# Hybrid RWKV and windowed-attention block with a gated convolution feed-forward network

A Trainium2 kernel in Tile, and a series of changes to it. Each change is traced through the code, then its result is given.

`mix_phase` computes the recurrent and attention branches and leaves their result in the DRAM tile `oT`; `ffn_phase` then applies the output projection, the norms and a gated convolutional feed-forward network. `FFN.run` walks groups of up to 512 prompt columns, the last with 64 sample columns more, and for each pair of hidden blocks issues `hidden` and then `project` for the pair before. Between the `hidden` calls it issues steps of `mixed` for the next group, which write `x2` and `xn` in DRAM; the first group's two units are interleaved before the loop. In `FFN`, TensorE multiplies split fp32r parts into PSUM tags `o` and `z` of four banks each, ScalarE and VectorE drain them, and DMAs on the sync and scalar queues move data. Slots of each tag are granted in first-write order and released after a tile's last accessor, and the framework inserts every semaphore wait.

## The inputs

The reference program's inputs, by name, type and shape:

~~~text
x_prompt: float32 [1, 2048, 1024]
x_sample: float32 [8, 8, 1024]
cache_k_win: float32 [1, 8, 128, 2, 64]
cache_v_win: float32 [1, 8, 128, 2, 64]
state_shift: float32 [1, 8, 1696]
state_wkv: float32 [1, 8, 8, 64, 64]
state_conv: float32 [1, 8, 2, 2816]
g_pre_mix: float32 [1, 1024]
w_in: float32 [1, 1024, 2464]
attn_sinks: float32 [1, 8]
mu_shift: float32 [1, 1696]
w0: float32 [1, 512]
w_decay_up: float32 [1, 32, 512]
a0: float32 [1, 512]
w_a_up: float32 [1, 32, 512]
w_g_up: float32 [1, 96, 512]
k_k: float32 [1, 512]
k_a: float32 [1, 512]
r_k: float32 [1, 8, 64]
gn_w: float32 [1, 512]
gn_b: float32 [1, 512]
w_out: float32 [1, 1024, 1024]
g_post_mix: float32 [1, 1024]
g_pre_ffn: float32 [1, 1024]
w_ffn_in: float32 [1, 1024, 5632]
conv_w: float32 [1, 3, 2816]
conv_b: float32 [1, 2816]
w_ffn_out: float32 [1, 2816, 1024]
g_post_ffn: float32 [1, 1024]
~~~

## The kernel

This version passes the check below. Parts that the changes do not touch are left out, as marked.

~~~python
import math
from contextlib import ExitStack
import numpy as np
import concourse.bass as bass
import concourse.tile as tile
from concourse import mybir
F32 = mybir.dt.float32
F32R = mybir.dt.float32r
I32 = mybir.dt.int32
AF = mybir.ActivationFunctionType
ALU = mybir.AluOpType
AX = mybir.AxisListType
PSUM = bass.MemoryType.PSUM
DRAM = bass.MemoryType.DRAM
D = 1024
KT = 8
HD = 64
NH = 8
WIN = 128
DB = 8
DS = 8
NS = DB * DS
FF = 2816
NF = FF // 128
DSH = 1696
RMS_EPS = 1e-6
GN_EPS = 64e-5
T = 256
CH = 64
NC_ = T // CH
TW = T + NS
NB = T // 128
CDEC = math.exp(-0.5)
NEG = -1e30
UW, GW = 288, 512 + NS
XB, WB, XT = 10, 7, 3
V_MU, V_W0, V_A0, V_KK, V_KA, V_RK, V_GW, V_GB, V_GPRE = 0, 14, 18, 22, 26, 30, 34, 38, 42
NV = 50
def newton(v, out, src, scale, eps, tmp):
    x, t = tmp
    v.tensor_scalar(out=x, in0=src, scalar1=scale, scalar2=eps, op0=ALU.mult, op1=ALU.add)
    v.tensor_scalar(out=out.bitcast(I32), in0=x.bitcast(I32), scalar1=1, scalar2=None, op0=ALU.arith_shift_right)
    v.tensor_scalar(out=out.bitcast(I32), in0=out.bitcast(I32), scalar1=-1.0, scalar2=float(0x5F3759DF), op0=ALU.mult, op1=ALU.add)
    for _ in range(3):
        v.tensor_tensor(out=t, in0=out, in1=out, op=ALU.mult)
        v.scalar_tensor_tensor(out=t, in0=t, scalar=-0.5, in1=x, op0=ALU.mult, op1=ALU.mult)
        v.scalar_tensor_tensor(out=out, in0=t, scalar=1.5, in1=out, op0=ALU.add, op1=ALU.mult)
def rsqrt(nc, pool, out, src, scale, eps, n, p, tag="nr"):
    newton(nc.vector, out, src, scale, eps, [pool.tile([128, 8], F32, tag=tag, name=f"nr{i}", bufs=2)[:p, :n] for i in range(2)])
def units(n):
    m = (n + UW - 1) // UW
    return [(i * (n // m), n // m) for i in range(m)]
class Seg:
    BUFS = {"k": 4}
    SHARED = {"v", "bv", "e", "arbk"}
    def __init__(self, c0, n, nb, nl, cl, sfx, scanm, prev, nxt):
        self.c0, self.n, self.nb, self.nl, self.cl, self.sfx = c0, n, nb, nl, cl, sfx
        self.scanm, self.prev, self.next = scanm, prev, nxt
class Mixer:
    def __init__(self, tc, nc, a, seq, oT, pools):
        self.tc, self.nc, self.a, self.seq, self.oT = tc, nc, a, seq, oT
        self.cp, self.sp, self.pp, self.dp = pools
        self.ip = self.sp
        self.gps = ExitStack()
        self.gp = self.gps.enter_context(tc.tile_pool(name="gp", bufs=2))
        self.banks = {}
        self.k_prev = None
        self.v_prev = None
        self.consts()
    def t2(self, name, w=512, p=128, dt=F32, tag="t2", bufs=None):
        t = self.sp.tile([128, w], dt, tag=tag, name=name, **({"bufs": bufs} if bufs else {}))
        return t if p == 128 else t[:p]
    def b4(self, shape, name, tag):
        return self.sp.tile(shape, F32, tag=tag, name=name, bufs={"G": 4, "s": 2, "Gs": 1, "st": 4, "um": 1}[tag])
    def ps(self, name, tag="wk"):
        tag = self.banks.get(tag, tag)
        return self.pp.tile([128, 512], F32, tag=tag, name=name, bufs={"gm": 2, "in": 1, "at": 2, "wk": 2, "py": 1}[tag])
    def rsqrt(self, out, src, scale, eps, n, p=128, tag="nr"):
        rsqrt(self.nc, self.sp, out, src, scale, eps, n, p, tag)
    def consts(self):
        nc, cp, a = self.nc, self.cp, self.a
        for n, shape in (("vec", [128, NV]), ("ident", [128, 128]), ("ones", [128, 128])):
            t = cp.tile(shape, F32, name=n)
# ... lines 84 to 87 left out
        self.omu = cp.tile([128, 14], F32, name="omu")
        v.tensor_scalar(out=self.omu, in0=vec[:, V_MU:V_MU + 14], scalar1=-1.0, scalar2=1.0, op0=ALU.mult, op1=ALU.add)
        self.hw0 = cp.tile([128, 4], F32, name="hw0")
        v.tensor_scalar(out=self.hw0, in0=vec[:, V_W0:V_W0 + 4], scalar1=0.5, scalar2=None, op0=ALU.mult)
        self.ha0 = cp.tile([128, 4], F32, name="ha0")
        v.tensor_scalar(out=self.ha0, in0=vec[:, V_A0:V_A0 + 4], scalar1=0.5, scalar2=None, op0=ALU.mult)
        self.hka = cp.tile([128, 4], F32, name="hka")
        v.tensor_scalar(out=self.hka, in0=vec[:, V_KA:V_KA + 4], scalar1=0.5, scalar2=None, op0=ALU.mult)
        self.oka = cp.tile([128, 4], F32, name="oka")
        v.tensor_scalar(out=self.oka, in0=vec[:, V_KA:V_KA + 4], scalar1=-0.5, scalar2=1.0, op0=ALU.mult, op1=ALU.add)
        self.scanm = cp.tile([128, TW], F32, name="scanm")
# ... lines 99 to 101 left out
        self.carry = cp.tile([128, 14, 1], F32, name="carry")
        nc.gpsimd.memset(self.carry, 0.0)
        self.nshift = cp.tile([128, 14, 8], F32, name="nshift")
        nc.gpsimd.memset(self.nshift, 0.0)
        self.S = []
        for i in range(2):
            s = cp.tile([128, 4, 128], F32, name=f"S{i}")
# ... lines 109 to 111 left out
    def more_consts(self):
        nc, cp, a = self.nc, self.cp, self.a
        for n, shape in (("sel", [128, 32]), ("blockones", [128, 128]),
                         ("wkmask", [128, 128]), ("amask", [128, 256]), ("sink", [128, 8]), ("g_up", [96, 512]),
                         ("smask", [128, 128]), ("samask", [128, 160]), ("ssink", [128, 2]), ("sshift", [128, 14, 8])):
            t = cp.tile(shape, F32, name=n)
            nc.sync.dma_start(out=t, in_=a[n])
            setattr(self, n, t)
    def stacks(self):
# ... lines 121 to 126 left out
        for j in range(2):
            w = cp.tile([96, 512], F32R, name=f"lw{j}")
# ... lines 129 to 135 left out
        self.sel2 = cp.tile([40, 512], F32R, name="sel2")
        self.d2 = cp.tile([40, TW], F32R, name="d2")
# ... lines 138 to 141 left out
    def stack(self, t, s, j):
        nc = self.nc
        x = self.sp.tile([96, s.n], F32R, tag=f"ls{j}" + s.sfx, name="ls", bufs=1)
        q, o = slice(32 * j, 32 * j + 32), slice(32 - 32 * j, 64 - 32 * j)
        nc.scalar.copy(out=x[q], in_=t[q])
        nc.vector.tensor_copy(out=x[64:96], in_=t[q])
        nc.vector.tensor_tensor(out=x[o], in0=t[q], in1=x[q].bitcast(F32), op=ALU.subtract)
        return x
    def vcol(self, base, i, p=128):
        return self.vec[:p, base + i:base + i + 1]
    def prep_x(self, t0, n, c0):
# ... lines 153 to 155 left out
        ss = sp.tile([128, 4], F32, tag="ss", name="ss", bufs=2)
# ... lines 157 to 163 left out
        rs = sp.tile([128, 4], F32, tag="rs", name="rs", bufs=2)
        self.rsqrt(rs[:w, :nt], ss[:w, :nt], 1.0 / D, RMS_EPS, nt, w)
        pb = self.ps("rb_ps", "in")
        for i in range(nt):
            dg = sp.tile([128, 128], F32, tag="dg", name="dg", bufs=1)
# ... lines 169 to 179 left out
    def gemm(self, src, m):
# ... lines 181 to 184 left out
        for k0 in (0, KT // 2):
            w = gp.tile([128, KT // 2, 128], F32, tag="w", name="w", bufs=3)
            nc.sync.dma_start(out=w[:, :, :m], in_=src[:, k0:k0 + KT // 2, :])
            wh = gp.tile([128, KT // 2, 128], F32R, tag="wh", name="wh", bufs=3)
            nc.scalar.copy(out=wh[:, :, :m], in_=w[:, :, :m])
            wl = gp.tile([128, KT // 2, 128], F32R, tag="wl", name="wl", bufs=3)
# ... lines 191 to 201 left out
    def f(self, s, tag, name, bufs):
        own = s.sfx and tag not in Seg.SHARED
        return self.sp.tile([128, s.n], F32, tag=tag + s.sfx if own else tag, name=name + s.sfx, bufs=Seg.BUFS.get(tag, 1) if own else bufs)
    def shift(self, i, pss, tag, bufs):
# ... lines 206 to 208 left out
        for s, ps in zip(self.segs, pss):
            r3 = lambda t: t.rearrange("p (b l) -> p b l", l=s.nl)
            out = self.f(s, tag, tag, bufs)
            h = sp.tile([128, s.nb, s.nl + 1], F32, tag="h" + s.sfx, name="h", bufs=2)[:m]
# ... lines 213 to 221 left out
    def rwkv_inputs(self):
# ... lines 223 to 229 left out
        for s, t in zip(segs, sg):
# ... lines 231 to 233 left out
            s.EC = self.sp.tile([128, s.n // s.cl, 4], F32, tag="ec" + s.sfx, name="ec", bufs=2)
# ... lines 235 to 255 left out
    def pair_inputs(self, s, p, k, r, vt):
# ... lines 257 to 269 left out
        e1 = sp.tile([128, n // s.cl, s.cl + 1], F32, tag="e1" + s.sfx, name="e1", bufs=2)
# ... lines 271 to 274 left out
        ar = sp.tile([128, n // 64, 128], F32, tag="arbk", name="ar", bufs=16)
        bk = sp.tile([128, n // 64, 128], F32, tag="arbk", name="bk", bufs=16)
# ... lines 277 to 296 left out
    def scores(self, G, ars, bks, mask):
        nc = self.nc
        pe, po = self.ps("sc_e"), self.ps("sc_o")
        for p in range(4):
            nc.tensor.matmul(pe[:, 128 * p:128 * p + 128], bks[p][0:64], ars[p][0:64], start=True, stop=True)
            nc.tensor.matmul(po[:, 128 * p:128 * p + 128], bks[p][64:128], ars[p][64:128], start=True, stop=True)
        m = mask.unsqueeze(1).to_broadcast([128, 4, 128])
        Gv = G.rearrange("p (q e) t -> p e q t", e=2)
        for i, ps in enumerate((pe, po)):
            nc.vector.tensor_tensor(out=Gv[:, i], in0=ps.rearrange("p (q t) -> p q t", t=128), in1=m, op=ALU.mult)
        return G
    def invert(self, Gs, steps):
# ... lines 309 to 312 left out
        dg = self.dp.tile([128, 1024], F32, tag="dg", name="dgr")
# ... lines 314 to 319 left out
        gb = self.ip.tile([128, 32, 32], F32, tag="iv", name="gb", bufs=3)
        nc.sync.dma_start(out=gb[:nb], in_=dg[:nb, :].rearrange("q (s t) -> q s t", t=32))
        tt = self.ip.tile([128, 32, 32], F32, tag="iv", name="tt", bufs=3)
        tmp = self.ip.tile([128, 32, 32], F32, tag="iv", name="tmp", bufs=3)
# ... lines 324 to 337 left out
        dx = self.dp.tile([128, 1024], F32, tag="dx", name="dxr")
        nc.sync.dma_start(out=dx[:nb, :], in_=xx[:nb].rearrange("q s t -> q (s t)"))
        if full:
            dt = self.dp.tile([128, 1024], F32, tag="dt", name="dtr")
            nc.scalar.dma_start(out=dt[:nb, :], in_=tt[:nb].rearrange("q s t -> q (s t)"))
        for c, G in enumerate(Gs):
# ... lines 344 to 347 left out
            if full:
                zt = sp.tile([64, 256], F32, tag="zt", name="zt", bufs=2)
# ... lines 350 to 360 left out
    def bk_tok(self, bks, name):
        nc = self.nc
        ps = self.ps("bkt")
        for p in range(4):
            nc.tensor.transpose(ps[:, 128 * p:128 * p + 128], bks[p], self.ident)
        t = self.t2(name, tag="bkt", bufs=2)
        nc.scalar.copy(out=t, in_=ps)
        return t
# ... lines 369 to 384 left out
    def outputs(self, py, G, uv, state):
        nc = self.nc
        hq = [slice(64 * h, 64 * h + 64) for h in range(NH)]
        for p in range(4):
            for i, (l, r) in enumerate(state(p)):
                nc.tensor.matmul(py[:, 128 * p:128 * p + 128], l, r, start=p == 0 and i == 0, stop=False)
        for h in range(NH):
            nc.tensor.matmul(py[:, hq[h]], G[:, h, 64:128], uv[:, hq[h]], start=False, stop=h == NH - 1)
    def chain(self, s, Gs):
        nc, sp, v = self.nc, self.sp, self.nc.vector
        AR, BK, V, EC = s.AR, s.BK, s.V, s.EC
# ... lines 396 to 400 left out
        for c in range(NC_):
# ... lines 402 to 415 left out
            se = sp.tile([128, 4, 64], F32, tag="se", name="se", bufs=1)
# ... lines 417 to 432 left out
    def groupnorm(self, y, w=128):
        nc, sp, v = self.nc, self.sp, self.nc.vector
        y3 = y[:w].rearrange("q (h d) -> q h d", d=HD)
        st = sp.tile([128, 8], F32, tag="st", name="st", bufs=4)[:w]
# ... lines 437 to 441 left out
        var = sp.tile([128, 8], F32, tag="st", name="var", bufs=4)[:w]
        v.tensor_reduce(out=var, in_=sq.rearrange("q (h d) -> q h d", d=HD), op=ALU.add, axis=AX.X)
        rs = sp.tile([128, 8], F32, tag="st", name="rsg", bufs=4)[:w]
        self.rsqrt(rs, var, 1.0 / HD, GN_EPS, 8, w, "nrg")
        v.tensor_tensor(out=y3, in0=y3, in1=rs.unsqueeze(2).to_broadcast([w, 8, HD]), op=ALU.mult)
    def finish(self, ys, s, t0):
        nc, v = self.nc, self.nc.vector
        n, BV, sg = s.n, s.BV, s.sg
# ... lines 450 to 464 left out
    def qkv(self, g):
        nc, sp, a, v = self.nc, self.sp, self.a, self.nc.vector
        segs = self.segs
        for s in segs:
# ... lines 469 to 472 left out
            s.q = sp.tile([128, 4, s.n], F32, tag="q" + s.sfx, name="q", bufs=1)
# ... lines 474 to 485 left out
        for s, ps in zip(segs, self.gemm(a["w_all"][17], 128)):
# ... lines 487 to 489 left out
            s.vts = sp.tile([w, s.n // w, 128], F32, tag="vt" + s.sfx, name="vts", bufs=1 if s.sfx else 2)
# ... lines 491 to 494 left out
    def softmax(self, s, w, sink, nh, kw):
        nc, sp, v = self.nc, self.sp, self.nc.vector
        small = lambda n: sp.tile([128, 8], F32, tag="sm", name=n, bufs=10)[:w, :nh]
# ... lines 498 to 564 left out
    def sample_attend(self, sg):
# ... lines 566 to 570 left out
        qs = sp.tile([128, DB, 4, DS], F32, tag="bkt", name="qs", bufs=2)
# ... lines 572 to 574 left out
        for hb in range(2):
            s = sp.tile([128, 2, 192], F32, tag="rhs", name="ssc", bufs=2)
            for kv in range(2):
                q_ = slice(64 * kv, 64 * kv + 64)
                pk = self.ps("ssc", "at")
                for b in range(4):
                    nc.tensor.matmul(pk[32 * b:32 * b + 32, 0:128], qs[q_, 4 * hb + b].rearrange("p g l -> p (g l)"), kc[q_, 4 * hb + b, :],
                                     start=True, stop=True)
                nc.tensor.matmul(pk[:, 128:192], qs[q_, 4 * hb:4 * hb + 4].rearrange("p b g l -> p (b g l)"), kx[q_],
                                 start=True, stop=True)
                v.scalar_tensor_tensor(out=s[:, kv, 0:128], in0=pk[:, 0:128], scalar=0.125, in1=self.samask[:, 0:128], op0=ALU.mult, op1=ALU.add)
                m0 = 128 + 32 * hb
                v.memset(s[:, kv, 128:192], NEG)
                v.scalar_tensor_tensor(out=s[:, kv, m0:m0 + 32], in0=pk[:, m0:m0 + 32], scalar=0.125, in1=self.samask[:, 128:160],
                                       op0=ALU.mult, op1=ALU.add)
            self.softmax(s, 128, self.ssink, 2, 192)
            po = self.ps("spo", "at")
            for kv in range(2):
                pt = self.ps("spt", "at")
                nc.tensor.transpose(pt[:, 0:128], s[:, kv, 0:128], self.ident)
                nc.tensor.transpose(pt[0:64, 128:256], s[:, kv, 128:192], self.ident)
                pT = self.t2("spT", tag="y", bufs=1)
                nc.scalar.copy(out=pT[:, 0:128], in_=pt[:, 0:128])
                nc.scalar.copy(out=pT[0:64, 128:256], in_=pt[0:64, 128:256])
                q_ = slice(64 * kv, 64 * kv + 64)
                nc.tensor.matmul(po[q_, 0:128], vnew[:, q_], pT[0:64, 128:256], start=True, stop=False)
                for b in range(4):
                    nc.tensor.matmul(po[q_, 32 * b:32 * b + 32], vc[:, 4 * hb + b, q_], pT[:, 32 * b:32 * b + 32], start=False, stop=b == 3)
            nc.scalar.copy(out=o.rearrange("p (g b l) -> p b g l", g=4, l=DS)[:, 4 * hb:4 * hb + 4],
                           in_=po[:, 0:128].rearrange("p (b g l) -> p b g l", g=4, l=DS))
        nc.sync.dma_start(out=self.oT[0:4, :, self.seq:self.seq + NS].rearrange("j p t -> p j t"),
                          in_=o.rearrange("p (j t) -> p j t", t=NS))
    def sample_rwkv(self, s):
        nc, sp, a, v = self.nc, self.sp, self.a, self.nc.vector
        hh = [slice(0, 64), slice(64, 128)]
        SAR, SBK, V, SEC = [t[:, 0, :] for t in s.AR], [t[:, 0, :] for t in s.BK], s.V, s.EC
        G = s.G
        pv = self.ps("svt")
        for p in range(4):
            nc.tensor.transpose(pv[:64, 128 * p:128 * p + 128], V[p], self.ident)
        uv = self.t2("uvs", tag="bkt", bufs=2)
        nc.scalar.copy(out=uv[64:128], in_=pv[0:64])
        bkt = self.bk_tok(SBK, "bkts")
        bm = self.t2("bm", tag="bm", bufs=1).rearrange("q (b t) -> q b t", t=64)
        nc.scalar.dma_start(out=bm, in_=a["bmask"])
        sts = []
        for p in range(4):
            st = self.b4([128, DB, 128], "st0", "st")
            nc.gpsimd.memset(st, 0.0)
            for q in hh:
                nc.sync.dma_start(out=st[q, :, q], in_=a["s0T"][p, q])
            sts.append(st)
        def masked(x):
            def state(p):
                am = sp.tile([128, DB, 64], F32, tag="rhs", name="am", bufs=2)
                nc.gpsimd.tensor_tensor(out=am, in0=SAR[p][:, x:x + 64].unsqueeze(1).to_broadcast([128, DB, 64]), in1=bm, op=ALU.mult)
                return [(am[:, b, :], sts[p][:, b, :]) for b in range(DB)]
            return state
# ... lines 633 to 635 left out
        y = self.t2("ysm", tag="y", bufs=1)
        nc.scalar.copy(out=y[0:64], in_=py[0:64])
        rm = sp.tile([128, DB], F32, tag="rm", name="rm", bufs=1)
        nc.scalar.dma_start(out=rm, in_=a["rowm2"])
        for p in range(4):
            um = self.b4([128, DB, 128], "um", "um")
            nc.gpsimd.tensor_tensor(out=um, in0=uv[:, 128 * p:128 * p + 128].unsqueeze(1).to_broadcast([128, DB, 128]),
                            in1=rm.unsqueeze(2).to_broadcast([128, DB, 128]), op=ALU.mult)
            st = sts[p]
            sn = sp.tile([128, DB, 64], F32, tag="rhs", name="sn", bufs=2)
            for hb in range(2):
                pS = self.ps("spS")
                nc.tensor.matmul(pS, bkt[:, 128 * p:128 * p + 128], um[:, 4 * hb:4 * hb + 4].rearrange("q b d -> q (b d)"),
                                 start=True, stop=True)
                p4 = pS.rearrange("q (b d) -> q b d", d=128)
                for q in hh:
                    v.tensor_tensor(out=sn[q, 4 * hb:4 * hb + 4], in0=p4[q, :, q], in1=st[q, 4 * hb:4 * hb + 4, q], op=ALU.add)
            nc.gpsimd.tensor_tensor(out=sn, in0=sn, in1=SEC[:, :, p].unsqueeze(2).to_broadcast([128, DB, 64]), op=ALU.mult)
            nc.sync.dma_start(out=a["o_wkv_s"][p], in_=sn)
        self.groupnorm(y, NS)
        self.finish([y], s, self.seq)
    def sample_place(self, on):
        self.sp, self.banks = (self.tp, {"wk": "gm", "py": "in", "at": "gm"}) if on else (self.ip, {})
    def sample_scores(self, sm):
        self.tp = self.gps.enter_context(self.tc.tile_pool(name="tp", bufs=1, reuse_waits="tile"))
        self.sample_place(True)
        sm.G = self.b4([128, NH, 128], "Gs", "Gs")
        self.scores(sm.G, [t[:, 0, :] for t in sm.AR], [t[:, 0, :] for t in sm.BK], self.smask)
        self.invert([sm.G], DS)
        self.sample_place(False)
    def sample(self, sm):
        nc, a = self.nc, self.a
        self.sample_place(True)
        self.sample_rwkv(sm)
        self.sample_attend(sm)
        pk = self.ps("pks", "at")
        nc.tensor.transpose(pk[:NS, 0:128], sm.kx, self.ident)
        ks = self.sp.tile([NS, 128], F32, tag="bm", name="ks", bufs=1)
        nc.scalar.copy(out=ks, in_=pk[:NS, 0:128])
        for new, old, t in (("o_k_s", "ck", ks), ("o_v_s", "cv", sm.vts[:, 0, :])):
            nc.sync.dma_start(out=a[new][:, 0:WIN - DS, :], in_=a[old][:, DS:, :])
            for b in range(DB):
                nc.scalar.dma_start(out=a[new][b, WIN - DS:, :], in_=t[DS * b:DS * b + DS])
        nc.scalar.dma_start(out=a["o_shift_s"], in_=self.nshift)
        self.sample_place(False)
    def start(self, g, sample):
        gp = self.gp
        pr = Seg(0, T, 1, T, CH, "", self.scanm[:, 0:T], self.carry, self.carry)
        sm = Seg(T, NS, DB, DS, DS, "_s", self.scanm[:, T:TW], self.sshift if sample else None, self.nshift)
        self.segs = [pr, sm] if sample else [pr]
        self.xhi = gp.tile([128, KT, TW], F32R, tag="xhi", name="xhi", bufs=1)
        self.xlo = gp.tile([128, KT, TW], F32R, tag="xlo", name="xlo", bufs=1)
        self.prep_x(T * g, T, 0)
        if sample:
            self.prep_x(self.seq, NS, T)
    def group(self, g, sample, last, nxt):
        nc, a = self.nc, self.a
        pr, sm = self.segs[0], self.segs[-1]
        self.rwkv_inputs()
        self.qkv(g)
        if nxt:
            self.start(*nxt)
        else:
            self.gps.close()
        if sample:
            self.sample_scores(sm)
# ... lines 702 to 710 left out
        self.finish(ys, pr, T * g)
        if last:
            nc.scalar.dma_start(out=a["o_k"], in_=pr.kx[:, T - 128:T])
            nc.scalar.dma_start(out=a["o_v"], in_=pr.vts[:, NB - 1, :])
# ... lines 715 to 717 left out
def y_rows(y, c):
    return y[64 * (c % 2):64 * (c % 2) + 64]
def mix_phase(tc, nc, a, seq, oT):
    with tc.tile_pool(name="cp", bufs=1) as cp, tc.tile_pool(name="sp", bufs=2) as sp, \
            tc.tile_pool(name="pp", bufs=2, space=PSUM) as pp, tc.tile_pool(name="dp", bufs=2, space=DRAM) as dp:
        m = Mixer(tc, nc, a, seq, oT, (cp, sp, pp, dp))
        ng = seq // T
        smp = [g == ng - 1 for g in range(ng)]
        m.start(0, smp[0])
        m.more_consts()
        m.stacks()
        for g in range(ng):
            m.group(g, smp[g], g == ng - 1, (g + 1, smp[g + 1]) if g + 1 < ng else None)
        m.gps.close()
def split_weights(nc, pool, src, bufs, parts=None):
    w = pool.tile([128, D], F32, tag="w", name="w", bufs=3)
    nc.sync.dma_start(out=w, in_=src)
    wh = pool.tile([128, D], F32R, tag="wh", name="wh", bufs=bufs)
    wl = pool.tile([128, D], F32R, tag="wl", name="wl", bufs=bufs)
    nc.scalar.copy(out=wh, in_=w)
    nc.gpsimd.tensor_tensor(out=wl, in0=w, in1=wh.bitcast(F32), op=ALU.subtract)
    return wh, wl
class FFN:
    def __init__(self, tc, nc, a, seq, oT, x2, xn, pools):
        self.tc, self.nc, self.a, self.seq, self.oT, self.x2, self.xn = tc, nc, a, seq, oT, x2, xn
        self.cp, self.sp, self.pp = pools
        cp = self.cp
        self.ones = cp.tile([128, 128], F32, name="fones")
        nc.scalar.dma_start(out=self.ones, in_=a["ones"])
        self.gT = cp.tile([128, 3 * KT], F32, name="gT")
        nc.scalar.dma_start(out=self.gT, in_=a["gT"])
        self.cw = cp.tile([128, NF, 4], F32, name="cw")
        nc.scalar.dma_start(out=self.cw, in_=a["cw"])
        self.sconv = cp.tile([128, NF, DB, 2], F32, name="sconv")
        nc.scalar.dma_start(out=self.sconv, in_=a["sconv"])
        self.nconv = cp.tile([128, NF, DB, 2], F32, name="nconv")
        self.zcar = cp.tile([128, NF, 2], F32, name="zcar")
        nc.gpsimd.memset(self.zcar, 0.0)
    def ps(self, name, tag, bufs):
        return self.pp.tile([128, 512], F32, tag=tag, name=name, bufs=bufs)
    def t(self, tag, bufs, w, dt=F32, width=UW):
        return self.sp.tile([128, width], dt, tag=tag, name=tag, bufs=bufs)[:, :w]
    def weights(self, src):
        return split_weights(self.nc, self.sp, src, WB)
    def parts(self, hi, lo, src, eng):
        self.nc.scalar.copy(out=hi, in_=src)
        eng.tensor_tensor(out=lo, in0=src, in1=hi.bitcast(F32), op=ALU.subtract)
    def square(self, acc, x, first):
        nc = self.nc
        if first:
            nc.scalar.activation(out=acc, in_=x, func=AF.Square)
        else:
            sq = self.t("sq", 2, x.shape[1])
            nc.scalar.activation(out=sq, in_=x, func=AF.Square)
            nc.gpsimd.tensor_tensor(out=acc, in0=acc, in1=sq, op=ALU.add)
    def rms(self, acc, w):
        v = self.nc.vector
        ps = self.ps("ms", "o", 4)[:, :w]
        self.nc.tensor.matmul(ps, self.ones, acc, start=True, stop=True)
        r = self.t("rb", 2, w)
        newton(v, r, ps, 1.0 / D, RMS_EPS, [self.t("nr", 2, w) for _ in range(2)])
        return r
    def mixed(self, t0, w, tag=("mx", KT, UW)):
        nc, a, v = self.nc, self.a, self.nc.vector
        hi, lo, m, st = [], [], [], {}
        def load():
            for k in range(KT):
                r = self.t("r", 3, w)
                nc.sync.dma_start(out=r, in_=self.oT[k, :, t0:t0 + w])
                hi.append(self.t("oh", KT, w, F32R)), lo.append(self.t("ol", KT, w, F32R))
                self.parts(hi[k], lo[k], r, v)
        def product(c):
            wh, wl = self.weights(a["w_out"][c])
            ps = self.ps("mx", "o", 4)[:, :w]
            for i, (u, x) in enumerate(((wh, hi), (wh, lo), (wl, hi))):
                for k in range(KT):
                    nc.tensor.matmul(ps, u[:, 128 * k:128 * k + 128], x[k], start=i == 0 and k == 0, stop=i == 2 and k == KT - 1)
            m.append(self.t(tag[0], tag[1], w, F32, tag[2]))
            nc.scalar.copy(out=m[c], in_=ps)
            if c == 0:
                st["s"] = self.t("sa", 2, w)
            self.square(st["s"], m[c], c == 0)
        def norm():
            st["r"] = self.rms(st["s"], w)
        def residual():
            st["s"] = self.t("sa", 2, w)
            for c in range(KT):
                x = self.t("xt", XT, w)
                nc.sync.dma_start(out=x, in_=a["xT"][:, c, t0:t0 + w])
                v.scalar_tensor_tensor(out=m[c], in0=m[c], scalar=self.gT[:, c:c + 1], in1=st["r"], op0=ALU.mult, op1=ALU.mult)
                v.tensor_tensor(out=m[c], in0=m[c], in1=x, op=ALU.add)
                nc.scalar.dma_start(out=self.x2[c, :, t0:t0 + w], in_=m[c])
                self.square(st["s"], m[c], c == 0)
        def store():
            for c in range(KT):
                x = self.t("xt", XT, w)
                v.scalar_tensor_tensor(out=x, in0=m[c], scalar=self.gT[:, KT + c:KT + c + 1], in1=st["r"], op0=ALU.mult, op1=ALU.mult)
                nc.scalar.dma_start(out=self.xn[c, :, t0:t0 + w], in_=x)
        two = lambda c: lambda: [product(c + i) for i in range(2)]
        rest = lambda: None
        return [load, two(0), two(2), two(4), two(6), rest, norm, residual, rest, norm, store]
    def load(self, t0, n, sample):
        nc, v = self.nc, self.nc.vector
        np_ = n - (NS if sample else 0)
        nblk = (n + 511) // 512
        blks = [(i * (n // nblk), n // nblk) for i in range(nblk)]
        xhi, xlo = [], []
        for k in range(KT):
            hi, lo = [self.t(x, XB, n, F32R, GW) for x in ("xhi", "xlo")]
            for o, w in units(n):
                r = self.t("r", 3, w)
                nc.sync.dma_start(out=r, in_=self.xn[k, :, t0 + o:t0 + o + w])
                self.parts(hi[:, o:o + w], lo[:, o:o + w], r, v)
            xhi.append(hi), xlo.append(lo)
        return t0, n, np_, blks, xhi, xlo, sample
    def project(self, grp, accs, fc, hid, w2):
        nc, v = self.nc, self.nc.vector
        for o, w in grp[3]:
            for c in range(KT):
                q = slice(128 * c, 128 * c + 128)
                ps = self.ps("pf", "o", 4)[:, :w]
                for j in range(2):
                    (hh, hl), (wh, wl) = hid[j], w2[j]
                    nc.tensor.matmul(ps, wh[:, q], hh[:, o:o + w], start=j == 0, stop=False)
                    nc.tensor.matmul(ps, wh[:, q], hl[:, o:o + w], start=False, stop=False)
                    nc.tensor.matmul(ps, wl[:, q], hh[:, o:o + w], start=False, stop=j == 1)
                acc = accs[c][:, o:o + w]
                if fc == 0:
                    v.tensor_copy(out=acc, in_=ps)
                else:
                    v.tensor_tensor(out=acc, in0=acc, in1=ps, op=ALU.add)
            if fc == NF - 2:
                for o2, w2_ in units(w):
                    self.close([x[:, o + o2:o + o2 + w2_] for x in accs], grp[0] + o + o2, w2_, grp[-1])
    def close(self, acc, t0, w, last):
        nc, a, v = self.nc, self.a, self.nc.vector
        xs = []
        def load():
            xs.append(self.t(*(("ol", KT) if last else ("xt", XT)), w))
            nc.sync.dma_start(out=xs[-1], in_=self.x2[len(xs) - 1, :, t0:t0 + w])
        for _ in range(KT if last else XT):
            load()
        s = self.t("sa", 2, w)
        for c in range(KT):
            self.square(s, acc[c], c == 0)
        r = self.rms(s, w)
        for c in range(KT):
            x = xs[c]
            v.scalar_tensor_tensor(out=acc[c], in0=acc[c], scalar=self.gT[:, 2 * KT + c:2 * KT + c + 1], in1=r, op0=ALU.mult, op1=ALU.mult)
            v.tensor_tensor(out=x, in0=x, in1=acc[c], op=ALU.add)
            nc.scalar.dma_start(out=a["y"][c, :, t0:t0 + w], in_=x)
            if len(xs) < KT:
                load()
    def run(self, groups):
        a = self.a
        todo = None
        steps = lambda t0, n, _: [s for o, w in units(n) for s in self.mixed(t0 + o, w)]
        t0, n, _ = groups[0]
        first = [s for i, (o, w) in enumerate(units(n)) for s in self.mixed(t0 + o, w, ("acc", KT, GW) if i else ("mx", KT, UW))]
        m = len(first) // 2
        for i in range(m + 5):
            for j in (i, m + i - 5):
                if i < m if j == i else j >= m:
                    first[j]()
        nxt = self.load(*groups[0])
        for gi in range(len(groups)):
            grp = nxt
            t0, n, np_, blks, xhi, xlo, sample = grp
            rest = steps(*groups[gi + 1]) if gi + 1 < len(groups) else []
            accs = None
            for fc in range(0, NF, 2):
                hid = []
                for f in range(fc, fc + 2):
                    hid.append(self.hidden(f, xhi, xlo, n, np_, blks, sample))
                    if rest:
                        rest.pop(0)()
                w2 = [self.weights(a["w2"][f]) for f in range(fc, fc + 2)]
                if todo:
                    self.project(*todo)
                if accs is None:
                    accs = [self.t("acc", KT, n, F32, GW) for _ in range(KT)]
                todo = (grp, accs, fc, hid, w2)
            if gi + 1 < len(groups):
                nxt = self.load(*groups[gi + 1])
        self.project(*todo)
    def hidden(self, f, xhi, xlo, n, np_, blks, sample):
        nc, sp, a, v = self.nc, self.sp, self.a, self.nc.vector
        pss = []
        for g in range(2):
            wh, wl = self.weights(a["w1"][f, g])
            out = []
            for o, w in blks:
                ps = self.ps("pz", "z", 4)
                for k in range(KT):
                    c = slice(128 * k, 128 * k + 128)
                    nc.tensor.matmul(ps[:, :w], wh[:, c], xhi[k][:, o:o + w], start=k == 0, stop=False)
                    nc.tensor.matmul(ps[:, :w], wh[:, c], xlo[k][:, o:o + w], start=False, stop=False)
                    nc.tensor.matmul(ps[:, :w], wl[:, c], xhi[k][:, o:o + w], start=False, stop=k == KT - 1)
                out.append(ps)
            pss.append(out)
        cw = lambda j: self.cw[:, f, j:j + 1]
        z = sp.tile([128, 580], F32, tag="zz", name="zz", bufs=2)
        c = sp.tile([128, GW], F32, tag="c", name="c", bufs=2)
        nc.gpsimd.tensor_copy(out=z[:, 0:2], in_=self.zcar[:, f, :])
        zs = None
        if sample:
            zs = sp.tile([128, DB, DS + 2], F32, tag="zs", name="zs", bufs=2)
            nc.gpsimd.tensor_copy(out=zs[:, :, 0:2], in_=self.sconv[:, f])
        for ps, (o, w) in zip(pss[0], blks):
            m = min(w, np_ - o)
            nc.scalar.copy(out=z[:, 2 + o:2 + o + m], in_=ps[:, :m])
            if m < w:
                nc.scalar.copy(out=zs[:, :, 2:], in_=ps[:, m:w].rearrange("p (b l) -> p b l", l=DS))
            nc.scalar.activation(out=c[:, o:o + w], in_=ps[:, :w], func=AF.Identity, scale=cw(2), bias=cw(3))
        for j in range(2):
            v.scalar_tensor_tensor(out=c[:, :np_], in0=z[:, j:j + np_], scalar=cw(j), in1=c[:, :np_], op0=ALU.mult, op1=ALU.add)
            if sample:
                cs = c[:, np_:n].rearrange("p (b l) -> p b l", l=DS)
                v.scalar_tensor_tensor(out=cs, in0=zs[:, :, j:j + DS], scalar=cw(j), in1=cs, op0=ALU.mult, op1=ALU.add)
        nc.gpsimd.tensor_copy(out=self.zcar[:, f, :], in_=z[:, np_:np_ + 2])
        if sample:
            nc.gpsimd.tensor_copy(out=self.nconv[:, f], in_=zs[:, :, DS:DS + 2])
        nc.scalar.activation(out=c[:, :n], in_=c[:, :n], func=AF.Silu)
        for ps, (o, w) in zip(pss[1], blks):
            v.tensor_tensor(out=c[:, o:o + w], in0=c[:, o:o + w], in1=ps[:, :w], op=ALU.mult)
        hh = sp.tile([128, GW], F32R, tag="hh", name="hh", bufs=4)
        hl = sp.tile([128, GW], F32R, tag="hl", name="hl", bufs=4)
        nc.scalar.copy(out=hh[:, :n], in_=c[:, :n])
        nc.gpsimd.tensor_tensor(out=hl[:, :n], in0=c[:, :n], in1=hh[:, :n].bitcast(F32), op=ALU.subtract)
        return hh, hl
    def finish(self):
        self.nc.scalar.dma_start(out=self.a["o_conv"], in_=self.zcar)
        self.nc.scalar.dma_start(out=self.a["o_conv_s"], in_=self.nconv)
def ffn_phase(tc, nc, a, seq, oT, x2, xn):
    with tc.tile_pool(name="cp2", bufs=1, reuse_waits="tile") as cp, tc.tile_pool(name="sp2", bufs=2, reuse_waits="tile") as sp, \
            tc.tile_pool(name="pp2", bufs=2, space=PSUM, reuse_waits="tile") as pp:
        m = FFN(tc, nc, a, seq, oT, x2, xn, (cp, sp, pp))
        starts = list(range(0, seq, 512))
        m.run([(t0, min(512, seq - t0) + (NS if t0 == starts[-1] else 0), t0 == starts[-1]) for t0 in starts])
        m.finish()
def layout(inp):
    f = lambda x: np.ascontiguousarray(x, dtype=np.float32)
    o = {}
    xp, xs = np.asarray(inp["x_prompt"])[0], np.asarray(inp["x_sample"]).reshape(NS, D)
    seq = xp.shape[0]
    x = np.concatenate([xp, xs], 0)
    n = x.shape[0]
    o["x"] = f(x)
    o["xT"] = f(x.T.reshape(KT, 128, n).transpose(1, 0, 2))
    w = np.asarray(inp["w_in"])[0]
    kt = lambda c: c.reshape(KT, 128, -1).transpose(1, 0, 2)
    rw = w[:, 768:]
    tiles = [rw[:, 512 + 128 * p:640 + 128 * p] for p in range(4)]
    tiles += [rw[:, 128 * p:128 * p + 128] for p in range(4)]
    tiles += [rw[:, 1024 + 128 * p:1152 + 128 * p] for p in range(4)]
    hq = lambda h: w[:, 64 * h:64 * h + 64]
    tiles += [np.concatenate([hq(g), hq(g + 4)], 1) for g in range(4)]
    tiles += [w[:, 512:640], w[:, 640:768]]
    o["w_all"] = f(np.stack([kt(t) for t in tiles]))
    o["w_l"] = f(kt(rw[:, 1536:]))
    def shift_tiles(v):
        v = np.asarray(v, np.float32).reshape(-1, DSH)
        out = np.zeros((14, 128, v.shape[0]), np.float32)
        for p in range(4):
            out[p] = v[:, 512 + 128 * p:640 + 128 * p].T
            out[4 + p] = v[:, 128 * p:128 * p + 128].T
            out[8 + p] = v[:, 1024 + 128 * p:1152 + 128 * p].T
        out[12, :64] = v[:, 1536:1600].T
        out[13, :96] = v[:, 1600:].T
        return out
# ... lines 988 to 996 left out
    o["ssink"] = f(np.tile(np.repeat(sink.reshape(2, 4).T, DS, axis=0), (4, 1)))
# ... lines 998 to 1013 left out
    o["sconv"] = f(np.asarray(inp["state_conv"])[0].reshape(DB, 2, NF, 128).transpose(3, 2, 0, 1))
    o["gT"] = f(np.stack([np.asarray(inp[k])[0] for k in ("g_post_mix", "g_pre_ffn", "g_post_ffn")]).reshape(3 * KT, 128).T)
    o.update(constants(seq))
    return o, seq
def constants(seq):
    o = {}
    i = np.arange(128)
    o["ident"] = np.eye(128, dtype=np.float32)
    o["ones"] = np.ones((128, 128), np.float32)
    o["blockones"] = ((i[:, None] // 64) == (i[None] // 64)).astype(np.float32)
    sel = np.zeros((128, 4, 8), np.float32)
# ... lines 1025 to 1035 left out
    l, b = i % DS, i // 32
    sa = np.zeros((128, 160), np.float32)
    sa[:, :128] = np.where(np.arange(128)[None] >= l[:, None], 0.0, NEG)
    c = np.arange(32)
    sa[:, 128:] = np.where((c[None] // DS == b[:, None]) & (c[None] % DS <= l[:, None]), 0.0, NEG)
    o["samask"] = sa
    bm = np.zeros((128, DB, 64), np.float32)
    for b in range(DB):
# ... lines 1044 to 1048 left out
    pos = np.concatenate([np.arange(seq), np.tile(4096 + np.arange(DS), DB)]).astype(np.float32)
    ang = inv[:, None] * pos[None]
    cos, sin = np.cos(ang), np.sin(ang)
    o["cosT"] = np.ascontiguousarray(np.tile(cos, (4, 1)), dtype=np.float32)
    o["sinT"] = np.ascontiguousarray(np.concatenate([-sin, sin, -sin, sin], 0), dtype=np.float32)
    return o
def out_shapes(seq):
    return {"y": (KT, 128, seq + NS), "o_k": (128, 128), "o_v": (128, 128), "o_shift": (128, 14), "o_wkv": (128, 4, 64),
            "o_conv": (128, NF, 2), "o_k_s": (DB, WIN, 128), "o_v_s": (DB, WIN, 128), "o_shift_s": (128, 14, DB),
            "o_wkv_s": (4, 128, DB, HD), "o_conv_s": (128, NF, DB, 2)}
# ... lines 1059 to 1061 left out
    def unshift(t):
        t = t.transpose(1, 0, 2)
        rows = [t[4 + p] for p in range(4)] + [t[p] for p in range(4)] + [t[8 + p] for p in range(4)] + [t[12, :64], t[13, :96]]
        return np.concatenate(rows, 0).T
# ... lines 1066 to 1079 left out
def program(tc, nc, a, seq):
    with tc.tile_pool(name="xd", bufs=1, space=DRAM) as xd:
        oT = xd.tile([KT, 128, seq + NS], F32, name="oT")
        x2 = xd.tile([KT, 128, seq + NS], F32, name="x2d")
        xn = xd.tile([KT, 128, seq + NS], F32, name="xnd")
        mix_phase(tc, nc, a, seq, oT)
        ffn_phase(tc, nc, a, seq, oT, x2, xn)
def kernel(**inputs):
    import concourse.bacc as bacc
    from concourse.bass_utils import run_bass_kernel_spmd
    arrays, seq = layout(inputs)
    nc = bacc.Bacc("TRN2", target_bir_lowering=False, num_devices=1)
    a = {n: nc.dram_tensor("in_" + n, x.shape, mybir.dt.from_np(x.dtype), kind="ExternalInput").ap() for n, x in arrays.items()}
    for n, shape in out_shapes(seq).items():
        a[n] = nc.dram_tensor("out_" + n, shape, F32, kind="ExternalOutput").ap()
    with tile.TileContext(nc) as tc:
        program(tc, nc, a, seq)
    r = run_bass_kernel_spmd(nc, [{"in_" + n: x for n, x in arrays.items()}], core_ids=[0]).results[0]
    return assemble({n: r["out_" + n] for n in out_shapes(seq)}, inputs, seq)
~~~

## The check

Each version is built for the chip and then run in the instruction-level simulator with its race detector on. The run must end, and the outputs must be finite and agree with the reference within bounds. A version can fail by a data race (a PSUM bank conflict among them), a semaphore race, a deadlock, NaN or inf, wrong values, a read of memory that it has not written, or a refusal by the build. The simulator fills memory that was never written with NaN and refuses most reads of bytes that still belong to an earlier tile. Tile gives a tile its slot at its first write; tiles of one tag take their slots in the order in which the code first writes them, while other ready work may be reordered; a deadlock over slots is found when the kernel is built.

## Change 1, to the kernel above

~~~diff
--- before.py
+++ after.py
@@ -777,7 +777,7 @@
         r = self.t("rb", 2, w)
         newton(v, r, ps, 1.0 / D, RMS_EPS, [self.t("nr", 2, w) for _ in range(2)])
         return r
-    def mixed(self, t0, w, tag=("mx", KT, UW)):
+    def mixed(self, t0, w):
         nc, a, v = self.nc, self.a, self.nc.vector
         hi, lo, m, st = [], [], [], {}
         def load():
@@ -792,7 +792,7 @@
             for i, (u, x) in enumerate(((wh, hi), (wh, lo), (wl, hi))):
                 for k in range(KT):
                     nc.tensor.matmul(ps, u[:, 128 * k:128 * k + 128], x[k], start=i == 0 and k == 0, stop=i == 2 and k == KT - 1)
-            m.append(self.t(tag[0], tag[1], w, F32, tag[2]))
+            m.append(self.t("mx", KT, w))
             nc.scalar.copy(out=m[c], in_=ps)
             if c == 0:
                 st["s"] = self.t("sa", 2, w)
@@ -814,8 +814,7 @@
                 v.scalar_tensor_tensor(out=x, in0=m[c], scalar=self.gT[:, KT + c:KT + c + 1], in1=st["r"], op0=ALU.mult, op1=ALU.mult)
                 nc.scalar.dma_start(out=self.xn[c, :, t0:t0 + w], in_=x)
         two = lambda c: lambda: [product(c + i) for i in range(2)]
-        rest = lambda: None
-        return [load, two(0), two(2), two(4), two(6), rest, norm, residual, rest, norm, store]
+        return [load, two(0), two(2), two(4), two(6), norm, residual, norm, store]
     def load(self, t0, n, sample):
         nc, v = self.nc, self.nc.vector
         np_ = n - (NS if sample else 0)
@@ -872,8 +871,7 @@
         a = self.a
         todo = None
         steps = lambda t0, n, _: [s for o, w in units(n) for s in self.mixed(t0 + o, w)]
-        t0, n, _ = groups[0]
-        first = [s for i, (o, w) in enumerate(units(n)) for s in self.mixed(t0 + o, w, ("acc", KT, GW) if i else ("mx", KT, UW))]
+        first = steps(*groups[0])
         m = len(first) // 2
         for i in range(m + 5):
             for j in (i, m + i - 5):
~~~

The change writes every unit's `mixed` products to tag `mx` with `KT` buffers and removes the empty `rest` steps, which shortens the interleaved first-group list. Two things are to be checked: whether the first unit's `store` can release its `mx` slots without waiting on the second unit's `product` calls, and whether the `ms` tile of the first unit's second `norm` gets a PSUM slot of tag `o`.

Each unit's list now has 9 steps, so `m` is 9, and `run` calls step i of the first unit and then step i - 5 of the second. At i = 6 that is `residual`, then `two(0)`; at i = 7 the last `norm`, then `two(2)`; at i = 8 `store`, then `two(4)`. The second unit's `nc.scalar.copy(out=m[c], in_=ps)` for c = 0 waits for one of 8 `mx` slots, all held by the first unit until its `store`. `store` needs that unit's own `m`, its last `norm` and `xt` slots. The `sa` tile of `residual` is written ahead of the second unit's, because i = 6 issues `residual` first. Nothing on that path waits for a second-unit product to be copied out.

Tag `o` has 4 slots. The first unit's 8 products drain into 8 `mx` slots, and `newton` drains the first `ms`. Next in tag order come second-unit products 0 and 1, then the last `ms`. The two stalled products hold 2 slots and `ms` takes the third. `store` follows, `mx` slots return, and the products drain. Later groups issue 18 steps unit by unit within 22 pops.

Verdict: it passes the check.

Result: the version passed the check.

## Change 2, on top of change 1

~~~diff
--- before.py
+++ after.py
@@ -777,7 +777,7 @@
         r = self.t("rb", 2, w)
         newton(v, r, ps, 1.0 / D, RMS_EPS, [self.t("nr", 2, w) for _ in range(2)])
         return r
-    def mixed(self, t0, w):
+    def mixed(self, t0, w, tag=("mx", KT, UW)):
         nc, a, v = self.nc, self.a, self.nc.vector
         hi, lo, m, st = [], [], [], {}
         def load():
@@ -814,7 +814,8 @@
                 v.scalar_tensor_tensor(out=x, in0=m[c], scalar=self.gT[:, KT + c:KT + c + 1], in1=st["r"], op0=ALU.mult, op1=ALU.mult)
                 nc.scalar.dma_start(out=self.xn[c, :, t0:t0 + w], in_=x)
         two = lambda c: lambda: [product(c + i) for i in range(2)]
-        return [load, two(0), two(2), two(4), two(6), norm, residual, norm, store]
+        rest = lambda: None
+        return [load, two(0), two(2), two(4), two(6), rest, norm, residual, rest, norm, store]
     def load(self, t0, n, sample):
         nc, v = self.nc, self.nc.vector
         np_ = n - (NS if sample else 0)
~~~

The change puts the two empty `rest` steps back into the list from `mixed` and adds a `tag` parameter that the body does not read. Two things are to be checked: whether the interleaving in `run` lets the first unit reach `store` before the second needs its `mx` slots, and whether the `sa` tile of the first unit's `residual` can be written in tag order.

The body still has `m.append(self.t("mx", KT, w))`, so both units share 8 `mx` slots. With the `rest` steps the list has 11 entries and `m` is 11. The first unit's last `norm` moves to i = 9 and its `store` to i = 10, while the second unit's `two(0)`, `two(2)` and `two(4)` stay at i = 6, 7 and 8. Six second-unit products are thus issued before that `norm`. Products 0 to 3 take the 4 slots of `o` and wait for `mx`; product 4 waits for `o`; the `ms` tile is queued behind product 5. Without `ms` there is no `store`, without `store` no `mx` slot returns, and without `mx` no `o` slot returns.

The `sa` order is first unit's product 0, second unit's product 0 at i = 6, first unit's `residual` at i = 7. In the version it starts from, `residual` was issued before `two(0)`. Here its `sa` follows a tile whose first write reads the second unit's `m[0]`, which has no `mx` slot. The squares for the last `norm` are blocked there as well, and the build finds a deadlock.

Verdict: it deadlocks.

Result: the version deadlocked.

~~~text
DeadlockException: Deadlock detected!
Tile zz_17599 (needed by I-17601, InstTensorCopy from kernel.py::920) is waiting for a slot of tag 'zz' (without tag= or offset=, a tile's tag is its name) of pool 'sp2' (bufs=2); all of that tag's slots are held by zz_17308, zz_17432.
Tile zs_28655 (needed by I-28656, InstTensorCopy from kernel.py::924) is waiting for a slot of tag 'zs' (without tag= or offset=, a tile's tag is its name) of pool 'sp2' (bufs=2); all of that tag's slots are held by zs_28141, zs_28276.
Tile mx_16866 (needed by I-16867, InstMatmult from kernel.py::794) is waiting for a slot of tag 'o' of pool 'pp2' (bufs=4); all of that tag's slots are held by mx_16660, mx_16695, mx_16794, mx_16830.
[cut]
~~~

## Change 3, to the kernel above

~~~diff
--- before.py
+++ after.py
@@ -795,27 +795,30 @@
             m.append(self.t(tag[0], tag[1], w, F32, tag[2]))
             nc.scalar.copy(out=m[c], in_=ps)
             if c == 0:
-                st["s"] = self.t("sa", 2, w)
+                st["s"] = self.t("sa", 3, w)
             self.square(st["s"], m[c], c == 0)
         def norm():
             st["r"] = self.rms(st["s"], w)
-        def residual():
-            st["s"] = self.t("sa", 2, w)
-            for c in range(KT):
+        def residual(c0):
+            if c0 == 0:
+                st["s"] = self.t("sa", 3, w)
+            for c in range(c0, c0 + KT // 2):
                 x = self.t("xt", XT, w)
                 nc.sync.dma_start(out=x, in_=a["xT"][:, c, t0:t0 + w])
                 v.scalar_tensor_tensor(out=m[c], in0=m[c], scalar=self.gT[:, c:c + 1], in1=st["r"], op0=ALU.mult, op1=ALU.mult)
                 v.tensor_tensor(out=m[c], in0=m[c], in1=x, op=ALU.add)
                 nc.scalar.dma_start(out=self.x2[c, :, t0:t0 + w], in_=m[c])
                 self.square(st["s"], m[c], c == 0)
-        def store():
-            for c in range(KT):
+        def store(c0):
+            for c in range(c0, c0 + KT // 2):
                 x = self.t("xt", XT, w)
                 v.scalar_tensor_tensor(out=x, in0=m[c], scalar=self.gT[:, KT + c:KT + c + 1], in1=st["r"], op0=ALU.mult, op1=ALU.mult)
                 nc.scalar.dma_start(out=self.xn[c, :, t0:t0 + w], in_=x)
-        two = lambda c: lambda: [product(c + i) for i in range(2)]
+        at = lambda f, c: lambda: f(c)
+        two = lambda c: [product(c + i) for i in range(2)]
         rest = lambda: None
-        return [load, two(0), two(2), two(4), two(6), rest, norm, residual, rest, norm, store]
+        return [load] + [at(two, c) for c in range(0, KT, 2)] + [rest, norm, at(residual, 0), at(residual, KT // 2), rest, norm,
+                                                                 at(store, 0), at(store, KT // 2)]
     def load(self, t0, n, sample):
         nc, v = self.nc, self.nc.vector
         np_ = n - (NS if sample else 0)
@@ -847,29 +850,37 @@
                 else:
                     v.tensor_tensor(out=acc, in0=acc, in1=ps, op=ALU.add)
             if fc == NF - 2:
-                for o2, w2_ in units(w):
-                    self.close([x[:, o + o2:o + o2 + w2_] for x in accs], grp[0] + o + o2, w2_, grp[-1])
+                for p, m in units(w):
+                    late = self.close([x[:, o + p:o + p + m] for x in accs], grp[0] + o + p, m, grp[-1])
+                    if grp[-1]:
+                        late()
+                    else:
+                        self.steps.insert(0, late)
     def close(self, acc, t0, w, last):
         nc, a, v = self.nc, self.a, self.nc.vector
         xs = []
         def load():
             xs.append(self.t(*(("ol", KT) if last else ("xt", XT)), w))
             nc.sync.dma_start(out=xs[-1], in_=self.x2[len(xs) - 1, :, t0:t0 + w])
-        for _ in range(KT if last else XT):
-            load()
-        s = self.t("sa", 2, w)
+        s = self.t("sa", 3, w)
         for c in range(KT):
             self.square(s, acc[c], c == 0)
-        r = self.rms(s, w)
-        for c in range(KT):
-            x = xs[c]
-            v.scalar_tensor_tensor(out=acc[c], in0=acc[c], scalar=self.gT[:, 2 * KT + c:2 * KT + c + 1], in1=r, op0=ALU.mult, op1=ALU.mult)
-            v.tensor_tensor(out=x, in0=x, in1=acc[c], op=ALU.add)
-            nc.scalar.dma_start(out=a["y"][c, :, t0:t0 + w], in_=x)
-            if len(xs) < KT:
-                load()
+        def late():
+            r = self.rms(s, w)
+            for c in range(KT):
+                if c == 0:
+                    for _ in range(KT if last else XT):
+                        load()
+                x = xs[c]
+                v.scalar_tensor_tensor(out=acc[c], in0=acc[c], scalar=self.gT[:, 2 * KT + c:2 * KT + c + 1], in1=r, op0=ALU.mult, op1=ALU.mult)
+                v.tensor_tensor(out=x, in0=x, in1=acc[c], op=ALU.add)
+                nc.scalar.dma_start(out=a["y"][c, :, t0:t0 + w], in_=x)
+                if len(xs) < KT:
+                    load()
+        return late
     def run(self, groups):
         a = self.a
+        self.steps = []
         todo = None
         steps = lambda t0, n, _: [s for o, w in units(n) for s in self.mixed(t0 + o, w)]
         t0, n, _ = groups[0]
@@ -883,23 +894,27 @@
         for gi in range(len(groups)):
             grp = nxt
             t0, n, np_, blks, xhi, xlo, sample = grp
-            rest = steps(*groups[gi + 1]) if gi + 1 < len(groups) else []
+            self.steps += steps(*groups[gi + 1]) if gi + 1 < len(groups) else []
             accs = None
             for fc in range(0, NF, 2):
                 hid = []
                 for f in range(fc, fc + 2):
                     hid.append(self.hidden(f, xhi, xlo, n, np_, blks, sample))
-                    if rest:
-                        rest.pop(0)()
+                    self.step()
                 w2 = [self.weights(a["w2"][f]) for f in range(fc, fc + 2)]
                 if todo:
                     self.project(*todo)
+                    if fc:
+                        self.step()
                 if accs is None:
                     accs = [self.t("acc", KT, n, F32, GW) for _ in range(KT)]
                 todo = (grp, accs, fc, hid, w2)
             if gi + 1 < len(groups):
                 nxt = self.load(*groups[gi + 1])
         self.project(*todo)
+    def step(self):
+        if self.steps:
+            self.steps.pop(0)()
     def hidden(self, f, xhi, xlo, n, np_, blks, sample):
         nc, sp, a, v = self.nc, self.sp, self.a, self.nc.vector
         pss = []
~~~

The change splits `residual` and `store` into halves, gives `sa` three buffers, and queues the later part of `close` in `self.steps` for non-last groups. Two things are to be checked: whether every queued `late` is issued before `project` writes the next group's `acc` tiles, and whether all `mixed` steps of the next group are popped before `self.load` reads its columns of `xn`.

A group that is not last has 512 columns, one block and two units, so `project` at `fc == NF - 2` queues two `late` functions. That call runs in the next group's round fc = 0, after its two pops, and `if fc:` allows no further pop there. In round fc = 2 the two `hidden` calls are each followed by `self.step()`, which takes one `late` from the front. `project` for fc = 0, the first writer of the new `acc` tiles, comes after both. All reads of the old `acc` slots are thus issued earlier, and their `ms` tiles precede the `pf` tiles in tag `o`. Meanwhile `sa` holds three tiles, one from the next unit's product 0 and two from `close`, in three slots. The third slot adds 288 × 4 = 1,152 bytes a partition, which brings `cp2` and `sp2` to 211,392, below the usable 208 KiB.

NF is 22, so a group has 11 rounds: 22 pops after `hidden` and 10 after `project`, 32 in all. `mixed` returns 13 steps, 26 for two units, and with two `late` functions the queue receives 28. It is empty before `self.load` reads `xn`. In the last group only the previous group's two `late` functions are queued, and its own are called directly.

Verdict: it passes the check.

Result: the version passed the check.

## Change 4, on top of change 3

~~~diff
--- before.py
+++ after.py
@@ -744,6 +744,8 @@
         cp = self.cp
         self.ones = cp.tile([128, 128], F32, name="fones")
         nc.scalar.dma_start(out=self.ones, in_=a["ones"])
+        self.ident = cp.tile([128, 128], F32, name="fident")
+        nc.scalar.dma_start(out=self.ident, in_=a["ident"])
         self.gT = cp.tile([128, 3 * KT], F32, name="gT")
         nc.scalar.dma_start(out=self.gT, in_=a["gT"])
         self.cw = cp.tile([128, NF, 4], F32, name="cw")
@@ -852,32 +854,32 @@
             if fc == NF - 2:
                 for p, m in units(w):
                     late = self.close([x[:, o + p:o + p + m] for x in accs], grp[0] + o + p, m, grp[-1])
-                    if grp[-1]:
-                        late()
-                    else:
-                        self.steps.insert(0, late)
+                    self.steps[0:0] = late
+                    while grp[-1] and self.steps:
+                        self.step()
     def close(self, acc, t0, w, last):
         nc, a, v = self.nc, self.a, self.nc.vector
         xs = []
         def load():
             xs.append(self.t(*(("ol", KT) if last else ("xt", XT)), w))
-            nc.sync.dma_start(out=xs[-1], in_=self.x2[len(xs) - 1, :, t0:t0 + w])
+            nc.sync.dma_start(out=xs[-1], in_=self.x2[len(xs) - 2, :, t0:t0 + w])
         s = self.t("sa", 3, w)
         for c in range(KT):
             self.square(s, acc[c], c == 0)
-        def late():
-            r = self.rms(s, w)
-            for c in range(KT):
+        def norm():
+            xs.append(self.rms(s, w))
+        def residual(c0):
+            for c in range(c0, c0 + KT // 2):
                 if c == 0:
                     for _ in range(KT if last else XT):
                         load()
-                x = xs[c]
-                v.scalar_tensor_tensor(out=acc[c], in0=acc[c], scalar=self.gT[:, 2 * KT + c:2 * KT + c + 1], in1=r, op0=ALU.mult, op1=ALU.mult)
+                x = xs[c + 1]
+                v.scalar_tensor_tensor(out=acc[c], in0=acc[c], scalar=self.gT[:, 2 * KT + c:2 * KT + c + 1], in1=xs[0], op0=ALU.mult, op1=ALU.mult)
                 v.tensor_tensor(out=x, in0=x, in1=acc[c], op=ALU.add)
                 nc.scalar.dma_start(out=a["y"][c, :, t0:t0 + w], in_=x)
-                if len(xs) < KT:
+                if len(xs) <= KT:
                     load()
-        return late
+        return [norm, lambda: residual(0), lambda: residual(KT // 2)]
     def run(self, groups):
         a = self.a
         self.steps = []
~~~

The change loads a `fident` tile and makes `close` return three steps per unit, placed at the front of `self.steps` and run at once for the last group. Two things are to be checked: whether the `mixed` steps are all popped before `self.load` reads `xn`, and whether every closing step that reads the old `acc` tiles can proceed before `project` needs their slots.

A group has 22 pops after `hidden` and 10 after `project`. Two units of `mixed` give 26 steps and two units of `close` give 6, so 32 pops meet 32 steps. The last `store` half is popped after `project` in round fc = 20, ahead of `self.load`, and that place holds.

`self.steps[0:0] = late` puts the second unit's three steps in front. In round fc = 2 the two pops before `project` issue only its `norm` and `residual(0)`. `project` for fc = 0 then issues 8 `pf` tiles in tag `o` and copies each to a new `acc` tile. The first unit's `norm` and both its halves are popped in round fc = 4. All 8 old `acc` tiles are still to be read by those halves, so no `acc` slot is free. `pf` tiles 0 to 3 hold the 4 slots of `o`, tile 4 waits, and the first unit's `ms` stands behind tile 7. Without `ms`, its `residual(0)` keeps 3 `xt` tiles loaded and cannot finish reading `acc`. `acc` waits for `residual`, that for `ms`, and `ms` for `pf` tiles that wait for `acc`: a deadlock.

Verdict: it deadlocks.

Result: the version deadlocked.

~~~text
DeadlockException: Deadlock detected!
Tile zs_28543 (needed by I-28544, InstTensorCopy from kernel.py::942) is waiting for a slot of tag 'zs' (without tag= or offset=, a tile's tag is its name) of pool 'sp2' (bufs=2); all of that tag's slots are held by zs_28143, zs_28278.
Tile oh_22914 (needed by I-22916, InstTensorCopy from kernel.py::765) is waiting for a slot of tag 'oh' (without tag= or offset=, a tile's tag is its name) of pool 'sp2' (bufs=8); all of that tag's slots are held by oh_20770, oh_20776, oh_20782, oh_20788, oh_20794, oh_20800, oh_20806, oh_20812.
Tile r_22930 (needed by I-22931, InstDMACopy from kernel.py::788) is waiting for a slot of tag 'r' (without tag= or offset=, a tile's tag is its name) of pool 'sp2' (bufs=3); all of that tag's slots are held by r_22912, r_22918, r_22924.
[cut]
~~~

## Change 5, on top of change 3

~~~diff
--- before.py
+++ after.py
@@ -744,6 +744,8 @@
         cp = self.cp
         self.ones = cp.tile([128, 128], F32, name="fones")
         nc.scalar.dma_start(out=self.ones, in_=a["ones"])
+        self.ident = cp.tile([128, 128], F32, name="fident")
+        nc.scalar.dma_start(out=self.ident, in_=a["ident"])
         self.gT = cp.tile([128, 3 * KT], F32, name="gT")
         nc.scalar.dma_start(out=self.gT, in_=a["gT"])
         self.cw = cp.tile([128, NF, 4], F32, name="cw")
@@ -850,34 +852,57 @@
                 else:
                     v.tensor_tensor(out=acc, in0=acc, in1=ps, op=ALU.add)
             if fc == NF - 2:
-                for p, m in units(w):
-                    late = self.close([x[:, o + p:o + p + m] for x in accs], grp[0] + o + p, m, grp[-1])
-                    if grp[-1]:
-                        late()
-                    else:
-                        self.steps.insert(0, late)
-    def close(self, acc, t0, w, last):
+                self.steps[0:0] = self.close(accs, grp[0], o, w, grp[-1])
+                while grp[-1] and self.steps:
+                    self.step()
+    def close(self, accs, t0, o, w, last):
         nc, a, v = self.nc, self.a, self.nc.vector
-        xs = []
-        def load():
-            xs.append(self.t(*(("ol", KT) if last else ("xt", XT)), w))
-            nc.sync.dma_start(out=xs[-1], in_=self.x2[len(xs) - 1, :, t0:t0 + w])
-        s = self.t("sa", 3, w)
-        for c in range(KT):
-            self.square(s, acc[c], c == 0)
-        def late():
-            r = self.rms(s, w)
+        us = units(w)
+        ss = []
+        for p, m in us:
+            ss.append(self.t("sa", 3, m))
             for c in range(KT):
-                if c == 0:
-                    for _ in range(KT if last else XT):
-                        load()
-                x = xs[c]
-                v.scalar_tensor_tensor(out=acc[c], in0=acc[c], scalar=self.gT[:, 2 * KT + c:2 * KT + c + 1], in1=r, op0=ALU.mult, op1=ALU.mult)
-                v.tensor_tensor(out=x, in0=x, in1=acc[c], op=ALU.add)
-                nc.scalar.dma_start(out=a["y"][c, :, t0:t0 + w], in_=x)
-                if len(xs) < KT:
+                self.square(ss[-1], accs[c][:, o + p:o + p + m], c == 0)
+        h = us[0][1] // -(-us[0][1] // 128)
+        runs = [(i, q, h) for i, (p, m) in enumerate(us) for q in range(0, m, h)]
+        st = {}
+        def norm():
+            ps = self.ps("ms", "o", 4)
+            for j, (i, q, m) in enumerate(runs):
+                nc.tensor.matmul(ps[:m, j:j + 1], ss[i][:, q:q + m], self.ones[:, 0:1], start=True, stop=True)
+            m, n = runs[0][2], len(runs)
+            st["r"] = self.sp.tile([128, 8], F32, tag="rs", name="rs", bufs=2)[:m, :n]
+            rsqrt(nc, self.sp, st["r"], ps[:m, :n], 1.0 / D, RMS_EPS, n, m, "nrs")
+        def spread():
+            ps = self.ps("rbp", "o", 4)
+            for j, (i, q, m) in enumerate(runs):
+                dg = self.sp.tile([128, 128], F32, tag="dg", name="dg", bufs=1)
+                v.tensor_scalar(out=dg[:m, :m], in0=self.ident[:m, :m], scalar1=st["r"][:, j:j + 1], scalar2=None, op0=ALU.mult)
+                e = us[i][0] + q
+                nc.tensor.matmul(ps[:, e:e + m], self.ones[:m], dg[:m, :m], start=True, stop=True)
+            st["b"] = [self.t("rb", 2, m) for p, m in us]
+            for b, (p, m) in zip(st["b"], us):
+                nc.scalar.copy(out=b, in_=ps[:, p:p + m])
+        def residual():
+            todo = [(c, i) for c in range(KT) for i in range(len(us))]
+            xs = []
+            def load():
+                c, i = todo[len(xs)]
+                p, m = us[i]
+                xs.append(self.t("r", 3, m))
+                nc.sync.dma_start(out=xs[-1], in_=self.x2[c, :, t0 + o + p:t0 + o + p + m])
+            for _ in range(2):
+                load()
+            for j, (c, i) in enumerate(todo):
+                if len(xs) < len(todo):
                     load()
-        return late
+                p, m = us[i]
+                y = self.t("xt", XT, m)
+                v.scalar_tensor_tensor(out=y, in0=accs[c][:, o + p:o + p + m], scalar=self.gT[:, 2 * KT + c:2 * KT + c + 1], in1=st["b"][i],
+                                       op0=ALU.mult, op1=ALU.mult)
+                (v if last and j % 2 else nc.gpsimd).tensor_tensor(out=y, in0=y, in1=xs[j], op=ALU.add)
+                nc.scalar.dma_start(out=a["y"][c, :, t0 + o + p:t0 + o + p + m], in_=y)
+        return [norm, lambda: (spread(), residual())]
     def run(self, groups):
         a = self.a
         self.steps = []
~~~

The change rewrites `close` to handle a whole block in two queued steps, computing the norm with positions on partitions and spreading it through a diagonal matmul with `ident`. Two things are to be checked: whether the columns of `runs`, `ps` and `rb` match the positions of `accs` for both block widths, and whether the tiles added to `cp2` and `sp2` fit in SBUF.

For w = 512, `us` is two units of 256 and h is 128, giving 4 runs; for w = 288 it is one unit, h is 96, giving 3 runs. In `norm`, run j reduces `ss[i][:, q:q + m]` against a column of ones into `ps[:m, j:j + 1]`, so position q + r of unit i sits on partition r, column j. `spread` multiplies `ident` by that column and writes `ps[:, e:e + m]` with e = p + q, which fills 512 or 288 columns of one bank. Every matmul is a whole group; the Trainium skill, page "PSUM — Partial Sum Buffer", says a starting matmul clears bits and not data, so earlier columns survive. Each `rb` takes `ps[:, p:p + m]` and meets `accs` at `o + p`.

`cp2` needs 4,480 bytes a partition with `fident`. `sp2` needs 206,272 with two `sa` buffers, 1,152 for the third, and 64 + 64 + 512 for `rs`, `nrs` and `dg`. The sum is 212,544, below the usable SBUF of about 212,800. Both closing steps are popped in round fc = 2 before `project` writes new `acc` tiles, and 28 steps meet 32 pops.

Verdict: it passes the check.

Result: the version passed the check.
